# A change to a kernel

A Trainium2 kernel in Tile. Each change is traced through the code before it is run; then its result is given, and at the end why.

## The inputs

From the reference program:

~~~python
D_MODEL = 1024
BATCH = 1
SEQ = 512
DEPTH = 1
HEAD_DIM = 64
MOBA_HEADS = 8
SB_HEADS = 8
MOBA_WIDTH = MOBA_HEADS * HEAD_DIM
SB_WIDTH = SB_HEADS * HEAD_DIM
MOBA_BLOCK = 256
MOBA_TOPK = 3
MOBA_QCHUNK = 64
SB_QBLOCK = 128
ROPE_THETA = 10000.0
D_FF = 2816
CONV_WIDTH = 3
N_BRANCHES = 2
RMS_EPS = 1e-6
NEG = -1e30
IN_SIZES = (MOBA_WIDTH, MOBA_WIDTH, MOBA_WIDTH, SB_WIDTH, SB_WIDTH, SB_WIDTH, N_BRANCHES * D_MODEL)
IN_COLS = sum(IN_SIZES)
IN_SPLITS = tuple(int(s) for s in np.cumsum(IN_SIZES)[:-1])
kernel_name = "hybrid_moba_stickbreaking_convglu"
_drawn_inputs = setup_inputs
def setup_inputs(seed: int = 0) -> dict:
    key = jax.random.key(seed)
    ks = jax.random.split(key, 14)
    f32 = jnp.float32
    nrm = lambda k, shape, fan: jax.random.normal(k, shape, f32) * (fan ** -0.5)
    return {
        "x": jax.random.normal(ks[0], (BATCH, SEQ, D_MODEL), f32),
        "g_mix": 1.0 + 0.01 * jax.random.normal(ks[1], (DEPTH, D_MODEL), f32),
        "w_in": nrm(ks[2], (DEPTH, D_MODEL, IN_COLS), D_MODEL),
        "b_gate": 0.01 * jax.random.normal(ks[3], (DEPTH, N_BRANCHES * D_MODEL), f32),
        "w_branch_a": nrm(ks[4], (DEPTH, MOBA_WIDTH, D_MODEL), MOBA_WIDTH),
        "w_branch_b": nrm(ks[5], (DEPTH, SB_WIDTH, D_MODEL), SB_WIDTH),
        "w_out": nrm(ks[6], (DEPTH, D_MODEL, D_MODEL), D_MODEL),
        "g_ffn": 1.0 + 0.01 * jax.random.normal(ks[7], (DEPTH, D_MODEL), f32),
        "w_up": nrm(ks[8], (DEPTH, D_MODEL, 2 * D_FF), D_MODEL),
        "conv_w": nrm(ks[9], (DEPTH, CONV_WIDTH, 2 * D_FF), CONV_WIDTH),
        "conv_b": 0.01 * jax.random.normal(ks[10], (DEPTH, 2 * D_FF), f32),
        "w_down": nrm(ks[11], (DEPTH, D_FF, D_MODEL), D_FF),
        "g_final": 1.0 + 0.01 * jax.random.normal(ks[12], (D_MODEL,), f32),
    }
def setup_inputs(seed=0):
    import zlib
    import numpy as np
    out = dict(_drawn_inputs(seed))
    spreads = {}
    factors = {'g_mix': 8.0, 'b_gate': 30.934, 'g_ffn': 32.687, 'conv_b': 32.635, 'g_final': 33.324}
    for name, (base, spread) in spreads.items():
        noise = np.random.default_rng([zlib.crc32(name.encode()), seed]).standard_normal(out[name].shape)
        drawn = base * np.exp(spread * noise) if base else spread * noise
        out[name] = __import__('jax').numpy.asarray(drawn.astype(out[name].dtype))
    for name, factor in factors.items():
        out[name] = (out[name] * factor).astype(out[name].dtype)
    return out
~~~

## The kernel

This version passes the check below.

~~~python
from contextlib import ExitStack
import numpy as np
import concourse.bass as bass
import concourse.tile as tile
from concourse import mybir
from concourse._compat import with_exitstack
from concourse.masks import make_identity
F32 = mybir.dt.float32
F32R = mybir.dt.float32r
BF = mybir.dt.bfloat16
AF = mybir.ActivationFunctionType
OP = mybir.AluOpType
AX = mybir.AxisListType
PSUM = bass.MemoryType.PSUM
S = 512
D = 1024
KT = D // 128
QT = S // 128
FF = 2816
FT = FF // 128
EPS = 1e-6
NG = 3
NWARM = 8
LAST = 4
WORDER = ([(n, k) for n in ("qk0", "va") for k in range(4)] + [("vb", g, h) for g in range(2) for h in range(2)]
          + [("mqk", p, n) for p in (2, 3) for n in range(2)] + [("sqk", p, n) for p in range(4) for n in range(2)]
          + [("g", i, b) for i in range(KT) for b in range(2)] + [("ab", i) for i in range(KT)]
          + [("out", i) for i in range(KT)] + [("up", i, b) for i in range(FT) for b in range(2)]
          + [("down", k) for k in range(FT)])
WIDX = {k: i for i, k in enumerate(WORDER)}
NEG = -1e30
@with_exitstack
def trunk_layer(ctx: ExitStack, tc: tile.TileContext, xT: bass.AP, w: bass.AP, vec: bass.AP,
                gfin: bass.AP, trig: bass.AP, out: bass.AP):
    nc = tc.nc
    def pool(stack, name, bufs, space=None, side=None):
        kw = {}
        if space is not None:
            kw["space"] = space
        if side is not None:
            kw["side"] = side
        return stack.enter_context(tc.tile_pool(name=name, bufs=bufs, reuse_waits="tile", **kw))
    consts = pool(ctx, "consts", 1)
    wraw = pool(ctx, "wraw", 3)
    wsp = pool(ctx, "wsp", 3)
    def wload(key, pieces=1, dst=None, eng=None):
        raw = wraw.tile([128, 1024], F32, name="raw")
        hi = (dst or wsp).tile([128, 1024], F32R, name="whi")
        lo = (dst or wsp).tile([128, 1024], F32R, name="wlo")
        n = 1024 // pieces
        for i in range(pieces):
            sl = slice(i * n, (i + 1) * n)
            (eng if eng is not None and i < 2 else nc.sync).dma_start(raw[:, sl], w[WIDX[key]][:, sl])
            if eng is not None and i == 1:
                nc.scalar.preload_act_table_set("sqrt_and_others")
        for i in range(pieces):
            sl = slice(i * n, (i + 1) * n)
            nc.scalar.activation(hi[:, sl], raw[:, sl], AF.Copy)
            nc.vector.tensor_sub(lo[:, sl], raw[:, sl], hi[:, sl].bitcast(F32))
        return hi, lo
    def mm3(ps, a, b, start, stop):
        nc.tensor.matmul(ps, a[0], b[0], start=start, stop=False)
        nc.tensor.matmul(ps, a[0], b[1], start=False, stop=False)
        nc.tensor.matmul(ps, a[1], b[0], start=False, stop=stop)
    def blk(t, k, n=128):
        return t[0][:, k * n:(k + 1) * n], t[1][:, k * n:(k + 1) * n]
    nvec = vec.shape[1]
    vecs = consts.tile([128, nvec], F32, name="vecs")
    gffn = vecs[:, 0:8]
    bgate = vecs[:, 8:24]
    cw = vecs[:, 24:24 + 3 * 44].rearrange("p (i t) -> p i t", i=3)
    cb = vecs[:, 156:200]
    warmb = consts.tile([128, 512], BF, name="warmb")
    nc.vector.memset(warmb, 0.0)
    ident = consts.tile([128, 128], F32, name="ident")
    make_identity(nc, ident)
    identb = consts.tile([128, 128], BF, name="identb")
    nc.vector.tensor_copy(identb, ident)
    ones = consts.tile([128, 2], F32, name="ones")
    nc.vector.memset(ones, 1.0)
    mf = consts.tile([128, 128], F32, name="mf")
    nc.gpsimd.memset(mf, 0.0)
    nc.gpsimd.affine_select(out=mf, in_=mf, pattern=[[-1, 128]], compare_op=OP.is_ge, fill=NEG, base=0,
                            channel_multiplier=1)
    maskb = consts.tile([128, 128], BF, name="maskb")
    nc.vector.tensor_copy(maskb, mf)
    pad = pool(ctx, "pad", 1, side="right")
    padt = pad.tile([128, 72], F32, name="padt")
    nc.vector.memset(padt, 0.0)
    ysta = ExitStack()
    yp = pool(ysta, "yp", 1, side="right")
    yhl = {("a", p): yp.tile([128, 2, S], F32R, name=f"ya{p}") for p in range(4)}
    hp = pool(ysta, "hp", 1, side="right")
    xg = [hp.tile([128, 2, S], F32R, name=f"xg{k}") for k in range(KT)]
    rb = hp.tile([128, S], F32, name="rb")
    asta = ExitStack()
    vp = pool(asta, "vp", 1)
    vb = vp.tile([128, QT, 512], F32, name="vb")
    def rstd_cols(sq, psp, tag, name):
        ps = psp.tile([128, 512], F32, name=tag)
        for t in range(QT):
            nc.tensor.matmul(ps[:, 2 * t:2 * t + 2], sq[:, t * 128:(t + 1) * 128], ones, start=True, stop=True)
        v = consts.tile([128, QT], F32, name=name + "v")
        nc.vector.tensor_scalar(v, ps[:, 0:2 * QT:2], 1.0 / D, EPS, op0=OP.mult, op1=OP.add)
        return rsqrt(v, QT, name)
    def rsqrt(v, n, name):
        s = consts.tile([128, n], F32, name=name + "s")
        nc.scalar.activation(s, v, AF.Sqrt)
        r = consts.tile([128, n], F32, name=name + "r")
        nc.vector.reciprocal(r, s)
        t = consts.tile([128, n], F32, name=name + "t")
        nc.vector.tensor_mul(t, r, r)
        nc.vector.scalar_tensor_tensor(t, t, -0.5, v, op0=OP.mult, op1=OP.mult)
        nc.vector.scalar_tensor_tensor(r, t, 1.5, r, op0=OP.add, op1=OP.mult)
        return r
    def bcast_rows(r, psp, tag, dst):
        ps = psp.tile([128, 512], F32, name=tag)
        for t in range(QT):
            nc.tensor.transpose(ps[:, t * 128:(t + 1) * 128], r[:, t:t + 1].to_broadcast([128, 128]), ident)
        nc.vector.tensor_copy(dst, ps)
    psA = ExitStack()
    pmm = pool(psA, "pmm", 2, PSUM)
    hlp = pool(asta, "hlp", 2)
    st1 = ExitStack()
    xp = pool(st1, "xp", 6)
    swp0 = pool(st1, "swp0", 4)
    p1 = pool(st1, "p1", 1, PSUM)
    ssq = xp.tile([128, S], F32, name="ssq", bufs=1)
    qk0 = [p1.tile([128, S], F32, name=f"q{j}") for j in range(4)]
    warm = pmm.tile([128, 512], F32, name="mm")
    for _ in range(NWARM):
        nc.tensor.matmul(warm, warmb[:, :128], warmb, start=True, stop=True)
    xks = {}
    def square(k):
        sq = xp.tile([128, S], F32, name="sq", bufs=2)
        nc.scalar.activation(sq, xks[k][:, :S], AF.Square)
        if k == 0:
            nc.vector.tensor_copy(ssq, sq)
        else:
            nc.vector.tensor_add(ssq, ssq, sq)
    for k in range(KT):
        xk = xks[k] = xp.tile([128, S + 1], F32, name="xk")
        nc.sync.dma_start(xk, xT[k])
        if k % 2 == 0:
            w0 = wload(("qk0", k // 2), 4 if k == 0 else 2, eng=nc.scalar if k == 0 else None)
        if k == 1:
            nc.sync.dma_start(vecs, vec)
        gm = xk[:, S:]
        if k == 0:
            nc.vector.tensor_scalar(xg[k][:, 0], xk[:, :S], gm, None, op0=OP.mult)
        else:
            xgi = nc.scalar.activation(xg[k][:, 0], xk[:, :S], AF.Copy, scale=gm)
        nc.vector.scalar_tensor_tensor(xg[k][:, 1], xk[:, :S], gm, xg[k][:, 0].bitcast(F32),
                                       op0=OP.mult, op1=OP.subtract)
        if k >= 3:
            with tc.issue_after(xgi.ins):
                square(k - 3)
        if k == KT - 1:
            for j in range(k - 2, KT):
                square(j)
            r1 = rstd_cols(ssq, pmm, "mm", "n1")
        for n, (i, j) in enumerate(((0, 0), (0, 1), (1, 0))):
            for c in range(4):
                nc.tensor.matmul(qk0[c], w0[i][:, (k % 2) * 512 + c * 128:(k % 2) * 512 + (c + 1) * 128],
                                 xg[k][:, j], start=(k == 0 and n == 0), stop=(k == KT - 1 and n == 2))
    bcast_rows(r1, pmm, "mm", rb)
    def vproj_a():
        ps = [pool_.tile([128, S], F32, name=n) for pool_, n in ((pmm, "mm"), (pmm, "mm"), (p1, "v0"), (p1, "v1"))]
        for k in range(KT):
            if k % 2 == 0:
                wt = wload(("va", k // 2))
            for t in range(QT):
                a = (xg[k][:, 0, t * 128:(t + 1) * 128], xg[k][:, 1, t * 128:(t + 1) * 128])
                mm3(ps[t], a, blk(wt, k % 2, 512), k == 0, k == KT - 1)
        for t in range(QT):
            if t % 2:
                nc.scalar.activation(va[:, t], ps[t], AF.Copy, scale=r1[:, t:t + 1])
            else:
                nc.vector.tensor_scalar(va[:, t], ps[t], r1[:, t:t + 1], None, op0=OP.mult)
    def vproj_b(g):
        wt = tuple(wload(("vb", g, h)) for h in range(2))
        for t in range(QT):
            if t % 2 == 0:
                ps = pmm.tile([128, S], F32, name="mm")
            o = ps[:, (t % 2) * 256:(t % 2 + 1) * 256]
            for k in range(KT):
                a = (xg[k][:, 0, t * 128:(t + 1) * 128], xg[k][:, 1, t * 128:(t + 1) * 128])
                mm3(o, a, blk(wt[k // 4], k % 4, 256), k == 0, k == KT - 1)
            if t % 2:
                dst = vb[:, t - 1:t + 1, g * 256:(g + 1) * 256]
                nc.scalar.activation(dst[:, 0], ps[:, :256], AF.Copy, scale=r1[:, t - 1:t])
                nc.vector.tensor_scalar(dst[:, 1], o, r1[:, t:t + 1], None, op0=OP.mult)
    mst = ExitStack()
    mp = pool(mst, "mp", 1, side="right")
    va = mp.tile([128, QT, 512], F32, name="va")
    rt = pool(mst, "rt", 2, side="right")
    mqkp = pool(mst, "mqkp", 4, side="right")
    swp = pool(mst, "swp", 2, side="right")
    tg = mp.tile([128, 2, S], F32, name="tg")
    nc.sync.dma_start(tg, trig)
    for i in range(2):
        nc.vector.tensor_mul(tg[:, i], tg[:, i], rb)
    def proj(wt):
        ps = pmm.tile([128, S], F32, name="mm")
        for k in range(KT):
            mm3(ps, blk(wt, k), (xg[k][:, 0], xg[k][:, 1]), k == 0, k == KT - 1)
        return ps
    def split_out(hl, o):
        nc.scalar.activation(hl[:, 0], o, AF.Copy)
        nc.vector.tensor_sub(hl[:, 1], o, hl[:, 0].bitcast(F32))
    stk = {}
    mq = {}
    def moba_half(p, n, P, tmp):
        pc = tmp.tile([128, S], F32, name="pc")
        nc.scalar.activation(pc, P, AF.Copy, scale=(0.125, 1.0)[n])
        sw = tmp.tile([128, S], F32, name="sw")
        for r in range(0, 128, 32):
            nc.scalar.dma_start(sw[r:r + 32], pc[r ^ 32:(r ^ 32) + 32])
        m1 = rt.tile([128, S], F32, name="m1")
        nc.vector.tensor_mul(m1, pc, tg[:, 0])
        nc.vector.tensor_mul(sw, sw, tg[:, 1])
        nc.vector.tensor_add(m1, m1, sw)
        hl = mqkp.tile([128, 2, S], F32R, name=f"hl{n}")
        split_out(hl, m1)
        mq.setdefault(p, []).append(hl)
        if n:
            stk["a", p] = [(*mq[p], h * 64) for h in range(2)]
    def moba_qk(p):
        for n in range(2):
            moba_half(p, n, proj(wload(("mqk", p, n))), swp)
    def sb_qk(p):
        sc = {}
        for n, nm in enumerate(("q", "k")):
            ps = proj(wload(("sqk", p, n)))
            o = hlp.tile([128, S], F32, name="o")
            if nm == "q":
                nc.vector.scalar_tensor_tensor(o, ps, 0.125, rb, op0=OP.mult, op1=OP.mult)
            else:
                nc.vector.tensor_mul(o, ps, rb)
            sc[nm] = sqkp.tile([128, 2, S], F32R, name=f"hl{nm}")
            split_out(sc[nm], o)
        stk["b", p] = [(sc["q"], sc["k"], h * 64) for h in range(2)]
    UNITS = ((0, 1), (2,), (3,))
    def scores(br, p, seg):
        sc = psc.tile([128, 2, 512], F32, name="sc")
        if br == "a":
            for j, (qt, o, n) in enumerate(seg):
                for h in range(2):
                    nc.tensor.matmul(sc[:, h, o + n - 128:o + n], identb, maskb, start=j == 0, stop=False,
                                     skip_group_check=True)
        for qt, o, n in seg:
            for m, (c, d) in enumerate(((0, 0), (0, 1), (1, 0))):
                for h in range(2):
                    q, k, r0 = stk[br, p][h]
                    nc.tensor.matmul(sc[:, h, o:o + n], q[r0:r0 + 64, c, qt * 128:(qt + 1) * 128],
                                     k[r0:r0 + 64, d, :n], start=br == "b" and m == 0, stop=m == 2,
                                     skip_group_check=True)
        return sc
    def weights_a(sc, seg):
        st_ = att.tile([128, 2, 4], F32, name="st", bufs=4)
        a = att.tile([128, 2, 512], F32, name="a1")
        for j, (qt, o, n) in enumerate(seg):
            nc.vector.reduce_max(st_[:, 0, 2 * j:2 * j + 2], sc[:, :, o:o + n], axis=AX.X, negate=True)
        for j, (qt, o, n) in enumerate(seg):
            for h in range(2):
                i = 2 * j + h
                nc.scalar.activation(a[:, h, o:o + n], sc[:, h, o:o + n], AF.Exp, bias=st_[:, 0, i:i + 1],
                                     accum_out=st_[:, 1, i:i + 1])
        nc.vector.reciprocal(st_[:, 1, :2 * len(seg)], st_[:, 1, :2 * len(seg)])
        for j, (qt, o, n) in enumerate(seg):
            for h in range(2):
                i = 2 * j + h
                nc.vector.tensor_scalar(a[:, h, o:o + n], a[:, h, o:o + n], st_[:, 1, i:i + 1], None, op0=OP.mult)
        return a
    def weights_b(sc, seg):
        W = seg[-1][1] + seg[-1][2]
        s1 = att.tile([128, 2, 512], F32, name="a1")
        nc.scalar.activation(s1[:, :, :W], sc[:, :, :W], AF.Sigmoid, scale=-1.0)
        be = att.tile([128, 2, 512], F32, name="a2")
        nc.scalar.activation(be[:, :, :W], sc[:, :, :W], AF.Sigmoid)
        for z, fill in ((s1, 1.0), (be, 0.0)):
            for qt, o, n in seg:
                zz = z[:, :, o + n - 128:o + n]
                nc.gpsimd.affine_select(out=zz, in_=zz, pattern=[[0, 2], [-1, 128]], compare_op=OP.is_ge,
                                        fill=fill, base=-1, channel_multiplier=1)
        R = att.tile([128, 2, 514], F32, name="R", bufs=2)
        for j, (qt, o, n) in enumerate(seg):
            r0 = o + j
            nc.vector.memset(R[:, :, r0 + n:r0 + n + 1], 1.0)
            for h in range(2):
                z = s1[:, h, o:o + n]
                nc.vector.tensor_tensor_scan(R[:, h, r0:r0 + n][:, ::-1], z[:, ::-1], z, 1.0,
                                             op0=OP.mult, op1=OP.bypass)
            nc.vector.tensor_mul(be[:, :, o:o + n], be[:, :, o:o + n], R[:, :, r0 + 1:r0 + n + 1])
        return be
    def attend(br, pairs):
        v = va if br == "a" else vb
        aT = {p: atp.tile([128, 2, 10 * 128], F32, name="aT") for p in pairs}
        for u, qts in enumerate(UNITS):
            seg = []
            for qt in qts:
                seg.append((qt, sum(s[2] for s in seg), (qt + 1) * 128))
            W = seg[-1][1] + seg[-1][2]
            scs = [scores(br, p, seg) for p in pairs]
            ws = [(weights_a if br == "a" else weights_b)(sc, seg) for sc in scs]
            for p, a in zip(pairs, ws):
                tp = ptr.tile([128, 2, 512], F32, name="tp")
                for h in range(2):
                    for c in range(0, W, 128):
                        last = nc.tensor.transpose(tp[:, h, c:c + 128], a[:, h, c:c + 128], ident)
                o = seg[0][0] * (seg[0][0] + 1) // 2 * 128
                if br == "b" or u % 2:
                    nc.scalar.activation(aT[p][:, :, o:o + W], tp[:, :, :W], AF.Copy)
                else:
                    nc.vector.tensor_copy(aT[p][:, :, o:o + W], tp[:, :, :W])
        av = ptr.tile([128, 2, 512], F32, name="tp")
        with tc.issue_after(last.ins):
            for j, p in enumerate(pairs):
                for qt in range(QT):
                    o = qt * (qt + 1) // 2 * 128
                    for kb in range(qt + 1):
                        for h in range(2):
                            nc.tensor.matmul(av[h * 64:(h + 1) * 64, j, qt * 128:(qt + 1) * 128],
                                             v[:, kb, (2 * p + h) * 64:(2 * p + h + 1) * 64],
                                             aT[p][:, h, o + kb * 128:o + (kb + 1) * 128],
                                             start=(kb == 0), stop=(kb == qt))
        for j, p in enumerate(pairs):
            y = yhl[br, p]
            nc.scalar.activation(y[:, 0], av[:, j], AF.Copy)
            nc.vector.tensor_sub(y[:, 1], av[:, j], y[:, 0].bitcast(F32))
    for p in range(2):
        for n in range(2):
            moba_half(p, n, qk0[2 * n + p], swp0)
    vproj_a()
    st1.close()
    atp = pool(asta, "atp", 2)
    att = pool(asta, "att", 2)
    psc = pool(psA, "psc", 2, PSUM)
    ptr = pool(psA, "ptr", 1, PSUM)
    attend("a", (0, 1))
    moba_qk(2)
    moba_qk(3)
    attend("a", (2, 3))
    mst.close()
    ybp = pool(ysta, "ybp", 1, side="right")
    for p in range(4):
        yhl["b", p] = ybp.tile([128, 2, S], F32R, name=f"yb{p}")
    sqkp = pool(ysta, "sqkp", 4, side="right")
    gsig = pool(ysta, "gsig", 6, side="right")
    sb_qk(0)
    sb_qk(1)
    vproj_b(0)
    attend("b", (0, 1))
    sb_qk(2)
    sb_qk(3)
    vproj_b(1)
    attend("b", (2, 3))
    def gate(i, b):
        ps = proj(wload(("g", i, b)))
        g = gsig.tile([128, S], F32, name="g")
        nc.vector.tensor_mul(g, ps, rb)
        return g
    pend = {}
    def gates(i):
        pend[i] = []
        for b in range(2):
            g = gate(i, b)
            nc.scalar.activation(g, g, AF.Sigmoid, bias=bgate[:, b * 8 + i:b * 8 + i + 1])
            pend[i].append(g)
    gates(0)
    for i in range(1, NG):
        gates(i)
    psA.close()
    psB = ExitStack()
    pmm = pool(psB, "pmm2", 6, PSUM)
    ptr = pool(psB, "ptr2", 2, PSUM)
    asta.close()
    x1p = pool(ctx, "x1p", 1)
    mst = ExitStack()
    mpool = pool(mst, "mpool", 1)
    mhl = [mpool.tile([128, 2, S], F32R, name=f"m{k}") for k in range(KT)]
    x1T = [x1p.tile([128, S], F32, name=f"x1T{k}") for k in range(KT)]
    for k in range(KT):
        nc.sync.dma_start(x1T[k], xT[k][:, :S])
    mtp = pool(mst, "mtp", 2)
    for i in range(KT):
        if i >= NG:
            gates(i)
        wab = wload(("ab", i))
        g = pend[i]
        for b, br in enumerate("ab"):
            ps = pmm.tile([128, S], F32, name="mm")
            for p in range(4):
                mm3(ps, blk(wab, b * 4 + p), (yhl[br, p][:, 0], yhl[br, p][:, 1]), p == 0, p == 3)
            nc.vector.tensor_mul(g[b], g[b], ps)
        nc.vector.tensor_add(g[0], g[0], g[1])
        split_out(mhl[i], g[0])
    ysta.close()
    hst = ExitStack()
    x1s = pool(hst, "x1s", 1, side="right")
    h2 = [x1s.tile([128, 2, S], F32R, name=f"h2{k}") for k in range(KT)]
    ssq2 = mtp.tile([128, S], F32, name="ssq2", bufs=1)
    for i in range(KT):
        wo = wload(("out", i))
        ps = pmm.tile([128, S], F32, name="mm")
        for k in range(KT):
            mm3(ps, blk(wo, k), (mhl[k][:, 0], mhl[k][:, 1]), k == 0, k == KT - 1)
        nc.vector.tensor_add(x1T[i], x1T[i], ps)
        nc.scalar.activation(h2[i][:, 0], x1T[i], AF.Copy, scale=gffn[:, i:i + 1])
        nc.vector.scalar_tensor_tensor(h2[i][:, 1], x1T[i], gffn[:, i:i + 1], h2[i][:, 0].bitcast(F32),
                                       op0=OP.mult, op1=OP.subtract)
        sq = mtp.tile([128, S], F32, name="sq2")
        nc.scalar.activation(sq, x1T[i], AF.Square)
        if i == 0:
            nc.vector.tensor_copy(ssq2, sq)
        else:
            nc.vector.tensor_add(ssq2, ssq2, sq)
    rb2 = x1s.tile([128, S], F32, name="rb2")
    def norm2():
        r2 = rstd_cols(ssq2, ptr, "tp", "n2")
        bcast_rows(r2, ptr, "tp", rb2)
    upq = [(i, b) for i in range(FT) for b in range(2)]
    def up_mm():
        wt = wload(("up",) + upq.pop(0))
        ps = pmm.tile([128, S], F32, name="mm")
        for k in range(KT):
            mm3(ps, blk(wt, k), (h2[k][:, 0], h2[k][:, 1]), k == 0, k == KT - 1)
        return ps
    ups = [up_mm()]
    norm2()
    ups.append(up_mm())
    mst.close()
    gp = pool(ctx, "gp", 1)
    gT = [gp.tile([128, 2, S], F32R, name=f"gT{i}") for i in range(FT)]
    ust = ExitStack()
    up = pool(ust, "up", 2)
    for i in range(FT):
        uc = []
        for b in range(2):
            ps = ups.pop(0) if ups else up_mm()
            c = b * FT + i
            u = up.tile([128, S], F32, name=f"u{b}")
            nc.vector.tensor_mul(u, ps, rb2)
            t = up.tile([128, S], F32, name=f"t{b}")
            nc.scalar.activation(t, u, AF.Identity, bias=cb[:, c:c + 1], scale=cw[:, 2, c:c + 1])
            nc.vector.scalar_tensor_tensor(t[:, 1:], u[:, :S - 1], cw[:, 1, c:c + 1], t[:, 1:],
                                           op0=OP.mult, op1=OP.add)
            nc.vector.scalar_tensor_tensor(t[:, 2:], u[:, :S - 2], cw[:, 0, c:c + 1], t[:, 2:],
                                           op0=OP.mult, op1=OP.add)
            uc.append(t)
        nc.scalar.activation(uc[0], uc[0], AF.Silu)
        nc.vector.tensor_mul(uc[0], uc[0], uc[1])
        split_out(gT[i], uc[0])
    psB.close()
    ust.close()
    hst.close()
    fin = pool(ctx, "fin", 1, side="right")
    on = fin.tile([128, QT, D], F32, name="on")
    lastw = pool(ctx, "lastw", 2)
    with ExitStack() as st:
        pd = pool(st, "pd", 1, PSUM)
        acc = {(t, h): pd.tile([128, 512], F32, name=f"d{t}{h}") for t in range(QT) for h in range(2)}
        def down(t, k, wt):
            a = (gT[k][:, 0, t * 128:(t + 1) * 128], gT[k][:, 1, t * 128:(t + 1) * 128])
            for h in range(2):
                if k == 0:
                    for i in range(4):
                        nc.tensor.matmul(acc[t, h][:, i * 128:(i + 1) * 128],
                                         x1T[4 * h + i][:, t * 128:(t + 1) * 128], ident, is_transpose=True,
                                         start=i == 0, stop=False)
                mm3(acc[t, h], a, blk(wt, h, 512), False, False)
        for k in range(FT - LAST):
            wt = wload(("down", k))
            for t in range(QT):
                down(t, k, wt)
        gb = fin.tile([128, D], F32, name="gb")
        nc.sync.dma_start(gb, gfin[None, :].to_broadcast([128, D]))
        wl = [wload(("down", FT - LAST + j), dst=lastw if j >= LAST - 2 else None) for j in range(LAST)]
        junk = fin.tile([128, 512], F32, name="junk")
        for t in range(QT):
            o = on[:, t]
            fs = consts.tile([128, 3], F32, name=f"fs{t}")
            for h in range(2):
                sl = slice(h * 512, (h + 1) * 512)
                ps = acc[t, h]
                for j in range(LAST):
                    k = FT - LAST + j
                    a = (gT[k][:, 0, t * 128:(t + 1) * 128], gT[k][:, 1, t * 128:(t + 1) * 128])
                    mm3(ps, a, (wl[j][0][:, sl], wl[j][1][:, sl]), False, j == LAST - 1)
                nc.scalar.activation(junk, ps, AF.Square, accum_out=fs[:, h:h + 1])
                if h == 0:
                    nc.vector.tensor_mul(o[:, sl], ps, gb[:, sl])
            nc.vector.tensor_scalar(fs[:, 2:3], fs[:, 0:1], 1.0 / D, EPS, op0=OP.mult, op1=OP.add)
            nc.vector.scalar_tensor_tensor(fs[:, 2:3], fs[:, 1:2], 1.0 / D, fs[:, 2:3], op0=OP.mult, op1=OP.add)
            r = rsqrt(fs[:, 2:3], 1, f"f{t}")
            for h in range(2):
                sl = slice(h * 512, (h + 1) * 512)
                if h == 0:
                    nc.scalar.activation(o[:, sl], o[:, sl], AF.Copy, scale=r)
                else:
                    nc.vector.scalar_tensor_tensor(o[:, sl], acc[t, h], r, gb[:, sl], op0=OP.mult, op1=OP.mult)
                (nc.scalar if h == 0 else nc.sync).dma_start(out[0, t * 128:(t + 1) * 128, sl], o[:, sl])
def pack(w_in, w_a, w_b, w_out, w_up, w_down):
    def rows(m, c):
        return m[:, c].reshape(m.shape[0] // 128, 128, len(c)).transpose(1, 0, 2).reshape(128, -1)
    c128 = np.arange(128)
    t = {}
    first = np.concatenate([np.arange(256), 512 + np.arange(256)])
    for k in range(4):
        t["qk0", k] = rows(w_in[k * 256:(k + 1) * 256], first)
    for p in (2, 3):
        for n, base in enumerate((0, 512)):
            t["mqk", p, n] = rows(w_in, base + p * 128 + c128)
    for j in range(4):
        t["va", j] = rows(w_in[j * 256:(j + 1) * 256], 1024 + np.arange(512))
    for g in range(2):
        for h in range(2):
            t["vb", g, h] = rows(w_in[h * 512:(h + 1) * 512], 2560 + g * 256 + np.arange(256))
    for p in range(4):
        for n, base in enumerate((1536, 2048)):
            t["sqk", p, n] = rows(w_in, base + p * 128 + c128)
    for i in range(KT):
        for b in range(2):
            t["g", i, b] = rows(w_in, 3072 + b * 1024 + i * 128 + c128)
        t["ab", i] = np.concatenate([rows(w_a, i * 128 + c128), rows(w_b, i * 128 + c128)], axis=1)
        t["out", i] = rows(w_out, i * 128 + c128)
    for i in range(FT):
        for b in range(2):
            t["up", i, b] = rows(w_up, b * FF + i * 128 + c128)
        t["down", i] = w_down[i * 128:(i + 1) * 128]
    return np.ascontiguousarray(np.stack([t[k] for k in WORDER]))
def kernel(**inputs):
    import concourse.bacc as bacc
    from concourse.bass_utils import run_bass_kernel_spmd
    a = {k: np.asarray(v) for k, v in inputs.items()}
    w = pack(a["w_in"][0], a["w_branch_a"][0], a["w_branch_b"][0], a["w_out"][0], a["w_up"][0], a["w_down"][0])
    xT = np.ascontiguousarray(np.concatenate([a["x"][0].T, a["g_mix"][0][:, None]], axis=1)).reshape(KT, 128, S + 1)
    def colv(v):
        return v.reshape(-1, 128).T
    vec = np.ascontiguousarray(np.concatenate(
        [colv(a["g_ffn"][0]), colv(a["b_gate"][0])]
        + [colv(a["conv_w"][0, i]) for i in range(3)] + [colv(a["conv_b"][0])], axis=1))
    inv = (10000.0 ** (-np.arange(32, dtype=np.float32) / np.float32(32))).astype(np.float32)
    ang = np.tile(inv, 4)[:, None] * np.arange(S, dtype=np.float32)[None, :]
    sign = np.where(np.arange(128) % 64 < 32, -1, 1).astype(np.float32)[:, None]
    trig = np.ascontiguousarray(np.stack([np.cos(ang), sign * np.sin(ang)], axis=1).astype(np.float32))
    arrays = {"xT": xT, "w": w, "vec": vec, "gfin": np.ascontiguousarray(a["g_final"]), "trig": trig}
    nc = bacc.Bacc("TRN2", target_bir_lowering=False, num_devices=1)
    args = [nc.dram_tensor(n, v.shape, mybir.dt.from_np(v.dtype), kind="ExternalInput").ap() for n, v in arrays.items()]
    out = nc.dram_tensor("out", (1, S, D), F32, kind="ExternalOutput").ap()
    with tile.TileContext(nc, schedule_with_timeline_sim=True) as tc:
        trunk_layer(tc, *args, out)
    r = run_bass_kernel_spmd(nc, [arrays], core_ids=[0])
    return r.results[0]["out"]
~~~

## The check

Each version is built for the chip and then run in the instruction-level simulator with its race detector on. The run must end, and the outputs must be finite and agree with the reference within bounds. A version can fail by a data race, a semaphore race, a deadlock, NaN or inf, wrong values, a read of memory that it has not written, or a refusal by the build. The simulator fills memory that was never written with NaN and refuses most reads of bytes that still belong to an earlier tile. Tile gives a tile its slot at its first write; tiles of one tag take their slots in the order in which the code first writes them, while other ready work may be reordered; a deadlock over slots is found when the kernel is built.

## Change 1, to the kernel above

~~~diff
--- before.py
+++ after.py
@@ -20,7 +20,7 @@
 FT = FF // 128
 EPS = 1e-6
 NG = 3
-NWARM = 8
+NWARM = 32
 LAST = 4
 WORDER = ([(n, k) for n in ("qk0", "va") for k in range(4)] + [("vb", g, h) for g in range(2) for h in range(2)]
           + [("mqk", p, n) for p in (2, 3) for n in range(2)] + [("sqk", p, n) for p in range(4) for n in range(2)]
@@ -40,6 +40,7 @@
         if side is not None:
             kw["side"] = side
         return stack.enter_context(tc.tile_pool(name=name, bufs=bufs, reuse_waits="tile", **kw))
+    ctx.enter_context(tc.manual_schedule(engines={mybir.EngineType.PE}))
     consts = pool(ctx, "consts", 1)
     wraw = pool(ctx, "wraw", 3)
     wsp = pool(ctx, "wsp", 3)
@@ -50,8 +51,8 @@
         n = 1024 // pieces
         for i in range(pieces):
             sl = slice(i * n, (i + 1) * n)
-            (eng if eng is not None and i < 2 else nc.sync).dma_start(raw[:, sl], w[WIDX[key]][:, sl])
-            if eng is not None and i == 1:
+            (eng if eng is not None and i == 0 else nc.sync).dma_start(raw[:, sl], w[WIDX[key]][:, sl])
+            if eng is not None and i == 0:
                 nc.scalar.preload_act_table_set("sqrt_and_others")
         for i in range(pieces):
             sl = slice(i * n, (i + 1) * n)
@@ -70,7 +71,7 @@
     bgate = vecs[:, 8:24]
     cw = vecs[:, 24:24 + 3 * 44].rearrange("p (i t) -> p i t", i=3)
     cb = vecs[:, 156:200]
-    warmb = consts.tile([128, 512], BF, name="warmb")
+    warmb = consts.tile([128, 128], BF, name="warmb")
     nc.vector.memset(warmb, 0.0)
     ident = consts.tile([128, 128], F32, name="ident")
     make_identity(nc, ident)
@@ -120,7 +121,6 @@
         nc.vector.tensor_copy(dst, ps)
     psA = ExitStack()
     pmm = pool(psA, "pmm", 2, PSUM)
-    hlp = pool(asta, "hlp", 2)
     st1 = ExitStack()
     xp = pool(st1, "xp", 6)
     swp0 = pool(st1, "swp0", 4)
@@ -129,7 +129,7 @@
     qk0 = [p1.tile([128, S], F32, name=f"q{j}") for j in range(4)]
     warm = pmm.tile([128, 512], F32, name="mm")
     for _ in range(NWARM):
-        nc.tensor.matmul(warm, warmb[:, :128], warmb, start=True, stop=True)
+        nc.tensor.matmul(warm[:, :128], warmb, warmb, start=True, stop=True)
     xks = {}
     def square(k):
         sq = xp.tile([128, S], F32, name="sq", bufs=2)
@@ -165,7 +165,7 @@
                                  xg[k][:, j], start=(k == 0 and n == 0), stop=(k == KT - 1 and n == 2))
     bcast_rows(r1, pmm, "mm", rb)
     def vproj_a():
-        ps = [pool_.tile([128, S], F32, name=n) for pool_, n in ((pmm, "mm"), (pmm, "mm"), (p1, "v0"), (p1, "v1"))]
+        ps = [pool_.tile([128, S], F32, name=n) for pool_, n in ((p1, "v0"), (p1, "v1"), (pmm, "mm"), (pmm, "mm"))]
         for k in range(KT):
             if k % 2 == 0:
                 wt = wload(("va", k // 2))
@@ -177,6 +177,26 @@
                 nc.scalar.activation(va[:, t], ps[t], AF.Copy, scale=r1[:, t:t + 1])
             else:
                 nc.vector.tensor_scalar(va[:, t], ps[t], r1[:, t:t + 1], None, op0=OP.mult)
+    mqkp = pool(ysta, "mqkp", 4, side="right")
+    hlp = pool(ysta, "hlp", 2, side="right")
+    mst = ExitStack()
+    mp = pool(mst, "mp", 1, side="right")
+    va = mp.tile([128, QT, 512], F32, name="va")
+    rt = pool(mst, "rt", 2, side="right")
+    swp = pool(mst, "swp", 2, side="right")
+    tg = mp.tile([128, 2, S], F32, name="tg")
+    nc.sync.dma_start(tg, trig)
+    for i in range(2):
+        nc.vector.tensor_mul(tg[:, i], tg[:, i], rb)
+    def proj(key, use):
+        wt = wload(key)
+        ps = pmm.tile([128, S], F32, name="mm")
+        for k in range(KT):
+            mm3(ps, blk(wt, k), (xg[k][:, 0], xg[k][:, 1]), k == 0, k == KT - 1)
+            if k < KT - 1:
+                yield 1.0
+        use(ps)
+        yield 1.0
     def vproj_b(g):
         wt = tuple(wload(("vb", g, h)) for h in range(2))
         for t in range(QT):
@@ -186,25 +206,19 @@
             for k in range(KT):
                 a = (xg[k][:, 0, t * 128:(t + 1) * 128], xg[k][:, 1, t * 128:(t + 1) * 128])
                 mm3(o, a, blk(wt[k // 4], k % 4, 256), k == 0, k == KT - 1)
+                if k < KT - 1:
+                    yield 0.5
             if t % 2:
                 dst = vb[:, t - 1:t + 1, g * 256:(g + 1) * 256]
                 nc.scalar.activation(dst[:, 0], ps[:, :256], AF.Copy, scale=r1[:, t - 1:t])
                 nc.vector.tensor_scalar(dst[:, 1], o, r1[:, t:t + 1], None, op0=OP.mult)
-    mst = ExitStack()
-    mp = pool(mst, "mp", 1, side="right")
-    va = mp.tile([128, QT, 512], F32, name="va")
-    rt = pool(mst, "rt", 2, side="right")
-    mqkp = pool(mst, "mqkp", 4, side="right")
-    swp = pool(mst, "swp", 2, side="right")
-    tg = mp.tile([128, 2, S], F32, name="tg")
-    nc.sync.dma_start(tg, trig)
-    for i in range(2):
-        nc.vector.tensor_mul(tg[:, i], tg[:, i], rb)
-    def proj(wt):
-        ps = pmm.tile([128, S], F32, name="mm")
-        for k in range(KT):
-            mm3(ps, blk(wt, k), (xg[k][:, 0], xg[k][:, 1]), k == 0, k == KT - 1)
-        return ps
+            yield 0.5
+    def fill(n):
+        while n > 0 and fillers:
+            try:
+                n -= next(fillers[0])
+            except StopIteration:
+                fillers.pop(0)
     def split_out(hl, o):
         nc.scalar.activation(hl[:, 0], o, AF.Copy)
         nc.vector.tensor_sub(hl[:, 1], o, hl[:, 0].bitcast(F32))
@@ -227,35 +241,38 @@
             stk["a", p] = [(*mq[p], h * 64) for h in range(2)]
     def moba_qk(p):
         for n in range(2):
-            moba_half(p, n, proj(wload(("mqk", p, n))), swp)
+            yield from proj(("mqk", p, n), lambda ps: moba_half(p, n, ps, swp))
     def sb_qk(p):
         sc = {}
-        for n, nm in enumerate(("q", "k")):
-            ps = proj(wload(("sqk", p, n)))
+        def use(n, nm, ps):
             o = hlp.tile([128, S], F32, name="o")
             if nm == "q":
                 nc.vector.scalar_tensor_tensor(o, ps, 0.125, rb, op0=OP.mult, op1=OP.mult)
             else:
                 nc.vector.tensor_mul(o, ps, rb)
-            sc[nm] = sqkp.tile([128, 2, S], F32R, name=f"hl{nm}")
+            sc[nm] = mqkp.tile([128, 2, S], F32R, name=f"hl{n}")
             split_out(sc[nm], o)
+        for n, nm in enumerate(("q", "k")):
+            yield from proj(("sqk", p, n), lambda ps: use(n, nm, ps))
         stk["b", p] = [(sc["q"], sc["k"], h * 64) for h in range(2)]
     UNITS = ((0, 1), (2,), (3,))
-    def scores(br, p, seg):
-        sc = psc.tile([128, 2, 512], F32, name="sc")
+    def scores(br, pairs, seg):
+        scs = [psc.tile([128, 2, 512], F32, name="sc") for _ in pairs]
         if br == "a":
-            for j, (qt, o, n) in enumerate(seg):
-                for h in range(2):
-                    nc.tensor.matmul(sc[:, h, o + n - 128:o + n], identb, maskb, start=j == 0, stop=False,
-                                     skip_group_check=True)
-        for qt, o, n in seg:
-            for m, (c, d) in enumerate(((0, 0), (0, 1), (1, 0))):
-                for h in range(2):
-                    q, k, r0 = stk[br, p][h]
-                    nc.tensor.matmul(sc[:, h, o:o + n], q[r0:r0 + 64, c, qt * 128:(qt + 1) * 128],
-                                     k[r0:r0 + 64, d, :n], start=br == "b" and m == 0, stop=m == 2,
-                                     skip_group_check=True)
-        return sc
+            for sc in scs:
+                for j, (qt, o, n) in enumerate(seg):
+                    for h in range(2):
+                        nc.tensor.matmul(sc[:, h, o + n - 128:o + n], identb, maskb, start=j == 0, stop=False,
+                                         skip_group_check=True)
+        for p, sc in zip(pairs, scs):
+            for qt, o, n in seg:
+                for m, (c, d) in enumerate(((0, 0), (0, 1), (1, 0))):
+                    for h in range(2):
+                        q, k, r0 = stk[br, p][h]
+                        nc.tensor.matmul(sc[:, h, o:o + n], q[r0:r0 + 64, c, qt * 128:(qt + 1) * 128],
+                                         k[r0:r0 + 64, d, :n], start=br == "b" and m == 0, stop=m == 2,
+                                         skip_group_check=True)
+        return scs
     def weights_a(sc, seg):
         st_ = att.tile([128, 2, 4], F32, name="st", bufs=4)
         a = att.tile([128, 2, 512], F32, name="a1")
@@ -293,37 +310,48 @@
                                              op0=OP.mult, op1=OP.bypass)
             nc.vector.tensor_mul(be[:, :, o:o + n], be[:, :, o:o + n], R[:, :, r0 + 1:r0 + n + 1])
         return be
-    def attend(br, pairs):
+    SEGS = []
+    for qts in UNITS:
+        seg = []
+        for qt in qts:
+            seg.append((qt, sum(s[2] for s in seg), (qt + 1) * 128))
+        SEGS.append(seg)
+    def attend(br, pairs, gaps):
         v = va if br == "a" else vb
         aT = {p: atp.tile([128, 2, 10 * 128], F32, name="aT") for p in pairs}
-        for u, qts in enumerate(UNITS):
-            seg = []
-            for qt in qts:
-                seg.append((qt, sum(s[2] for s in seg), (qt + 1) * 128))
+        ws = {}
+        def score(u):
+            scs = scores(br, pairs, SEGS[u])
+            for p, sc in zip(pairs, scs):
+                ws[u, p] = (weights_a if br == "a" else weights_b)(sc, SEGS[u])
+        def turn(u, p):
+            seg = SEGS[u]
             W = seg[-1][1] + seg[-1][2]
-            scs = [scores(br, p, seg) for p in pairs]
-            ws = [(weights_a if br == "a" else weights_b)(sc, seg) for sc in scs]
-            for p, a in zip(pairs, ws):
-                tp = ptr.tile([128, 2, 512], F32, name="tp")
-                for h in range(2):
-                    for c in range(0, W, 128):
-                        last = nc.tensor.transpose(tp[:, h, c:c + 128], a[:, h, c:c + 128], ident)
-                o = seg[0][0] * (seg[0][0] + 1) // 2 * 128
-                if br == "b" or u % 2:
-                    nc.scalar.activation(aT[p][:, :, o:o + W], tp[:, :, :W], AF.Copy)
-                else:
-                    nc.vector.tensor_copy(aT[p][:, :, o:o + W], tp[:, :, :W])
+            a = ws[u, p]
+            tp = ptr.tile([128, 2, 512], F32, name="tp")
+            for h in range(2):
+                for c in range(0, W, 128):
+                    nc.tensor.transpose(tp[:, h, c:c + 128], a[:, h, c:c + 128], ident)
+            o = seg[0][0] * (seg[0][0] + 1) // 2 * 128
+            if br == "b" or u % 2:
+                nc.scalar.activation(aT[p][:, :, o:o + W], tp[:, :, :W], AF.Copy)
+            else:
+                nc.vector.tensor_copy(aT[p][:, :, o:o + W], tp[:, :, :W])
+        steps = [(score, 0), (score, 1)] + [(turn, 0, p) for p in pairs] + [(score, 2)]
+        steps += [(turn, u, p) for u in (1, 2) for p in pairs]
+        for (f, *args), gap in zip(steps, gaps):
+            f(*args)
+            fill(gap)
         av = ptr.tile([128, 2, 512], F32, name="tp")
-        with tc.issue_after(last.ins):
-            for j, p in enumerate(pairs):
-                for qt in range(QT):
-                    o = qt * (qt + 1) // 2 * 128
-                    for kb in range(qt + 1):
-                        for h in range(2):
-                            nc.tensor.matmul(av[h * 64:(h + 1) * 64, j, qt * 128:(qt + 1) * 128],
-                                             v[:, kb, (2 * p + h) * 64:(2 * p + h + 1) * 64],
-                                             aT[p][:, h, o + kb * 128:o + (kb + 1) * 128],
-                                             start=(kb == 0), stop=(kb == qt))
+        for j, p in enumerate(pairs):
+            for qt in range(QT):
+                o = qt * (qt + 1) // 2 * 128
+                for kb in range(qt + 1):
+                    for h in range(2):
+                        nc.tensor.matmul(av[h * 64:(h + 1) * 64, j, qt * 128:(qt + 1) * 128],
+                                         v[:, kb, (2 * p + h) * 64:(2 * p + h + 1) * 64],
+                                         aT[p][:, h, o + kb * 128:o + (kb + 1) * 128],
+                                         start=(kb == 0), stop=(kb == qt))
         for j, p in enumerate(pairs):
             y = yhl[br, p]
             nc.scalar.activation(y[:, 0], av[:, j], AF.Copy)
@@ -337,39 +365,31 @@
     att = pool(asta, "att", 2)
     psc = pool(psA, "psc", 2, PSUM)
     ptr = pool(psA, "ptr", 1, PSUM)
-    attend("a", (0, 1))
-    moba_qk(2)
-    moba_qk(3)
-    attend("a", (2, 3))
+    def gates(i):
+        pend[i] = []
+        def use(b, ps):
+            g = gsig.tile([128, S], F32, name="g")
+            nc.vector.tensor_mul(g, ps, rb)
+            nc.scalar.activation(g, g, AF.Sigmoid, bias=bgate[:, b * 8 + i:b * 8 + i + 1])
+            pend[i].append(g)
+        for b in range(2):
+            yield from proj(("g", i, b), lambda ps: use(b, ps))
+    pend = {}
+    fillers = [moba_qk(2), moba_qk(3), sb_qk(0), sb_qk(1), vproj_b(0), sb_qk(2), sb_qk(3), vproj_b(1)]
+    fillers += [gates(i) for i in range(NG)]
+    GAPS_A = (14, 0, 4, 6, 4, 8, 4, 4)
+    GAPS_A2 = (10, 0, 3, 6, 3, 6, 3, 3)
+    GAPS_B = (9, 4, 4, 5, 4, 9, 5, 5)
+    attend("a", (0, 1), GAPS_A)
+    attend("a", (2, 3), GAPS_A2)
     mst.close()
     ybp = pool(ysta, "ybp", 1, side="right")
     for p in range(4):
         yhl["b", p] = ybp.tile([128, 2, S], F32R, name=f"yb{p}")
-    sqkp = pool(ysta, "sqkp", 4, side="right")
     gsig = pool(ysta, "gsig", 6, side="right")
-    sb_qk(0)
-    sb_qk(1)
-    vproj_b(0)
-    attend("b", (0, 1))
-    sb_qk(2)
-    sb_qk(3)
-    vproj_b(1)
-    attend("b", (2, 3))
-    def gate(i, b):
-        ps = proj(wload(("g", i, b)))
-        g = gsig.tile([128, S], F32, name="g")
-        nc.vector.tensor_mul(g, ps, rb)
-        return g
-    pend = {}
-    def gates(i):
-        pend[i] = []
-        for b in range(2):
-            g = gate(i, b)
-            nc.scalar.activation(g, g, AF.Sigmoid, bias=bgate[:, b * 8 + i:b * 8 + i + 1])
-            pend[i].append(g)
-    gates(0)
-    for i in range(1, NG):
-        gates(i)
+    attend("b", (0, 1), GAPS_B)
+    attend("b", (2, 3), GAPS_B)
+    fill(1000)
     psA.close()
     psB = ExitStack()
     pmm = pool(psB, "pmm2", 6, PSUM)
@@ -385,7 +405,8 @@
     mtp = pool(mst, "mtp", 2)
     for i in range(KT):
         if i >= NG:
-            gates(i)
+            fillers.append(gates(i))
+            fill(1000)
         wab = wload(("ab", i))
         g = pend[i]
         for b, br in enumerate("ab"):
~~~

### Trace

1. The diff in order. `NWARM` 8 to 32. PE is put under `manual_schedule`. The first weight load sends only piece 0 on the scalar queue. `warmb` shrinks to 128 columns. `hlp` moves to the right side under `ysta`. The warm matmuls write `warm[:, :128]`. `vproj_a` takes its PSUM tiles in another order. `mqkp` moves under `ysta` and replaces `sqkp`. `proj`, `vproj_b`, `moba_qk`, `sb_qk` and `gates` become generators run by `fill`. `scores` takes both pairs. `attend` runs a list of steps zipped with `gaps`, and its `issue_after` goes. The projections become `fillers`, and the late gates go through `fill(1000)`.

2. Warm-up. `nc.tensor.matmul(warm[:, :128], warmb, warmb, ...)` has K=128, M=128, N=128 in bf16, after `memset(warmb, 0.0)`. It stays in one bank and nothing reads `warm`. Legal.

3. First load. With 4 pieces, i=0 uses `nc.scalar` and i=1..3 use `nc.sync`. All four slices of 256 columns are still loaded before the copies that read them. The table preload moves one iteration earlier. Nothing is left unwritten.

4. `vproj_a`. t=0,1 use `v0`, `v1` and t=2,3 use the two `mm` slots. The earlier `mm` tiles (warm, the statistic, the broadcast) are released by reads or writes that do not depend on `vproj_a`. p1 has 6 banks and pmm has 2, which makes 8. With PE in code order, the statistic's matmuls precede the k=7 products; they need only `ssq`, which is fed by ACT and DVE from the loaded x. No cycle.

5. Space. During branch b the right side held yp 16, hp 34, ybp 16, sqkp 32 and gsig 12 KiB. Now mqkp's 32 KiB (two tags, 4 slots, 4 KiB each) stands in for sqkp. `hlp`'s 4 KiB leaves the left for the right, and `warmb` loses 768 bytes. In branch a mqkp was already on the right and hlp only changes side. The peak does not grow.

6. Late binding. Does `lambda ps: moba_half(p, n, ps, swp)` see a later n? `use(ps)` runs inside `proj` before `yield from` returns, so n and p are current. `pmm` is read when a generator runs: pool pmm before `psA.close()`, pmm2 afterwards. `fill(1000)` drains everything before that close.

7. Filler progress. A projection costs 8 units, a pair 16, and `vproj_b` 4·8·0.5 = 16. Thus mqk2 ends at 16, mqk3 at 32, sqk0 at 48, sqk1 at 64, vb0 at 80, sqk2 at 96, sqk3 at 112, vb1 at 128. GAPS_A sums to 44, GAPS_A2 to 34 (78 in all), and GAPS_B to 45 (123, then 168).
   - `stk["a", 3]` exists at 32, before the second attend.
   - `stk["b", 1]` exists at 64.
   - vb0 ends during the first gap of branch b, before its `av`.
   - sqk3 ends at 112, before the last attend.
   - Gates start past 128, when `gsig` exists.
   - `swp` and `rt` are last used at 32, before `mst.close()`.

8. mqkp slots. The fifth `hl0` is sqk0's q, at unit 40. Gaps 14+0+4+6+4 = 28 end after `(score, 2)`; the next 8 reach 36 and the next 4 reach 40. The a0 tiles had their last read in `score(2)`, already ahead on PE. sqk1 (56, 64) takes a1's slots after that same point. sqk2 and sqk3 (88 to 112) fall after the second attend's scores. No wait on later PE work.

9. att and PSUM slots, PE in code order. psc 4 banks, ptr 2, pmm 2. The third `a1` (unit 1, pair 0) needs `turn(0, p0)`, whose transposes need only unit 0's weights. The fourth needs `turn(0, p1)`, which needs the single `tp` slot, freed by the DVE copy from the turn before. In code that copy stands after unit 1's DVE work, which waits on the fourth `a1`. Is this a cycle? Only PE is named in `engines={mybir.EngineType.PE}`. On DVE the ready copy may go ahead, though first writes within one tag keep order. The chain opens. `score(2)` needs unit 1's sc tiles released, which follows. In branch b the `a2` tiles follow the same chain, and there the copy is on ACT.

10. `scores`. Two sc tiles of two banks each. The mask matmuls have `start=j == 0`, one per bank h; unit 0's second segment writes other columns of the same bank with start false. By the Trainium skill's page on PSUM, the first clears the bank's bits and later writes overwrite where clear and add where set. With masks of both tiles first, each bank still sees mask then scores in PE order.

11. The step list of `attend`, counted. `[(score, 0), (score, 1)]` gives 2. `[(turn, 0, p) for p in pairs]` gives 2. `[(score, 2)]` gives 1. `[(turn, u, p) for u in (1, 2) for p in pairs]` gives 4. Total 9. The gaps: (14, 0, 4, 6, 4, 8, 4, 4) is 8 entries; GAPS_A2 (10, 0, 3, 6, 3, 6, 3, 3) is 8; GAPS_B (9, 4, 4, 5, 4, 9, 5, 5) is 8. `zip(steps, gaps)` stops at the shorter list. Executed: score0, score1, turn(0,p0), turn(0,p1), score2, turn(1,p0), turn(1,p1), turn(2,p0). The ninth, `turn(2, pairs[1])`, never runs.

12. Does anything else write those bytes? For u=2, seg is `[(3, 0, 512)]`, so o = 3·4/2·128 = 768 and W = 512. `aT[p][:, :, 768:1280]` is written only by that turn. For pair 1 of the first attend, turn 0 writes columns 0:384 and turn 1 writes 384:768. The rest stays unwritten. No line after the loop takes up leftover steps.

13. Who reads them? In the `av` loop with j=1, qt=3, o = 768 and kb = 0..3, `aT[p][:, h, o + kb * 128:o + (kb + 1) * 128]` spans 768 to 1280 for both h. PE takes it as the moving operand. atp was opened after `st1.close()`, on the left side where xp and swp0 lay, so the bytes are either NaN fill or those of earlier tiles. Either is a read of bytes this tile never wrote, and it occurs in each of the four attends.

14. Remaining: late gates. For i≥3, `fill(1000)` drains one gate generator of 16 units. gsig has 6 slots; pend[i-3] is consumed before new tiles need its slots. Fine. The ws tile of the skipped turn has no PE reader, so its slot is released after its DVE use and cannot block.

15. Weighing. Deadlock was the main rival and steps 8 and 9 leave none. The fault of steps 11 to 13 is fixed by list lengths and is met on every schedule, at the first attend's `av` for pair 1, query tile 3. Were the read itself let through, NaN would follow in `ya1`. The forecast is a read of unwritten or earlier-tile memory.

Verdict before the run: it reads memory that it has not written, or goes out of bounds (chance of passing: 2 in 100).

### Result

The version read memory that it had not written, or went out of bounds.

~~~text
RuntimeError: Attempt to read data for sbuf tensor aT_600 (id: 92) accessed memory that's potentially conflicting with
  - xk_331 (line 142, id: 52)
~~~

## Trying a fix

Steps 11 to 13 found it: `aT_600` (id 92) is read by `av` where no turn wrote, and its bytes still belong to `xk_331` (id 52, line 142). `zip` must pair the ninth step; padding there mends all four calls and keeps every filler count.

~~~diff
--- before.py
+++ after.py
@@ -340,5 +340,5 @@
         steps = [(score, 0), (score, 1)] + [(turn, 0, p) for p in pairs] + [(score, 2)]
         steps += [(turn, u, p) for u in (1, 2) for p in pairs]
-        for (f, *args), gap in zip(steps, gaps):
+        for (f, *args), gap in zip(steps, (*gaps, 0)):
             f(*args)
             fill(gap)
~~~

Nine steps now meet nine gaps, so `turn(2, pairs[1])` writes columns 768 to 1280 before `av` reads them in each attend. The added 0 leaves the filler totals at 44, 78, 123 and 168. The new risk is one more `tp` tile on the single `ptr` slot, freed by the preceding copy, and one more reader of the last `a1` or `a2` tile, already ahead of the next attend on PE. A hidden second fault is possible, but none shows in the counts. Chance of passing: 88 in 100.

The patched version passed the check.

The run confirms that the ninth gap cures the fault: `turn(2, pairs[1])` is traced in all four calls and no second fault shows. The patched version was not run on a chip. The patch adds that turn's own data dependences, the slot waits on the `tp` and the `a1` or `a2` tiles it uses (its own, and those of the later tiles on those slots) and its place in PE's code order, and gives up nothing of the change, since the appended 0 runs no filler work. A ninth entry in each of `GAPS_A`, `GAPS_A2` and `GAPS_B` would mend it as well.

## Why change 1 failed

The deciding rules are Python's `zip`, which drops the surplus steps without an error, and the check's refusal to read an earlier tile's bytes. Before the change no gap list stood beside the steps: `attend` looped over all of `UNITS` and all of `pairs`, so every column block was written before `av`.

A chip would be harmed (not run): the matmul would use leftover bytes as attention weights, since nothing ever writes the right ones.

The trace in hindsight. The forecast before the first run was right, and steps 11 to 13 decided it. Recounted, the gap sums 44, 34 and 45, the filler totals up to 128 and the column ranges hold.

Step 15 says more than the code supports in "NaN would follow in `ya1`". The message shows the bytes overlapping an `xk` tile, which holds loaded input, so NaN is not certain; finite wrong weights are possible too.

The result settles the "either" of step 13 for the reported read: an earlier tile's data. The patched version leaves the pool and slot changes, the manual PE schedule and the place of the filler work alone, and it passes. That supports the closings of steps 4 to 10, except that of step 5: `hlp` now stays open under `ysta` through the loop over `("ab", i)`, where the right side holds 4 KiB more than before. With `mtp` counted whole, the pools other than `consts`, `wraw`, `wsp` and `pad` go from 164 KiB to 168 KiB there, while in branch b they take about 166 KiB in both versions, and `consts` gives back less than 1 KiB, so "The peak does not grow" is false, though the pools still fit. Step 9 rested on the check's rule that other ready work may be reordered.

To carry over. When a change drives work by zipping a step list with a hand-written tuple, count both for every tuple, and if the tuple is shorter, find which write drops out and who reads its columns.
